# A change to a kernel

A Trainium2 kernel in Tile. Each change is traced through the code before it is run; then its result is given, and at the end why.

## The inputs

From the reference program:

~~~python
D_MODEL = 1024
BATCH = 1
SEQ = 1024
DEPTH = 2
CTX_LEN = 256
GRID_W = 64
N_MIXERS = 3
MIXER_POOL = 0
MIXER_ATTN = 1
MIXER_RET = 2
POOL_WINDOWS = (2, 4, 8, 16)
POOL_GROUP = D_MODEL // 4
ATTN_HEADS = 8
ATTN_KV_HEADS = 2
ATTN_HEAD_DIM = D_MODEL // ATTN_HEADS
ATTN_GROUP = ATTN_HEADS // ATTN_KV_HEADS
Q_BLOCK = 128
ROPE_THETA = 10000.0
RET_HEADS = 4
RET_DK = D_MODEL // RET_HEADS
RET_DV = 2 * D_MODEL // RET_HEADS
RET_CHUNK = 128
D_FF = 2816
CONV_WIDTH = 3
EPS = 1e-6
kernel_name = 'hybrid_pool_gqa_retention_convffn_dit'
_drawn_inputs = setup_inputs
def setup_inputs(seed: int = 0) -> dict:
    key = jax.random.key(seed)
    ks = jax.random.split(key, 22)
    n_pool, n_attn, n_ret = _layer_counts()
    d = D_MODEL
    def nrm(k, shape):
        return jax.random.normal(k, shape, jnp.float32)
    def w(k, shape, fan_in, gain=1.0):
        return nrm(k, shape) * (gain * fan_in ** -0.5)
    def ones_noise(k, shape):
        return 1.0 + 0.05 * nrm(k, shape)
    decay_base = jnp.asarray(np.log(2.0 ** (5 + np.arange(RET_HEADS)) - 1.0).astype(np.float32))
    return {
        'x': nrm(ks[0], (BATCH, SEQ, d)),
        'c': nrm(ks[1], (BATCH, d)),
        'ctx': nrm(ks[2], (BATCH, CTX_LEN, d)),
        'c_ctx': nrm(ks[3], (d,)),
        'ada_w': w(ks[4], (DEPTH, d, 6 * d), d, 0.5),
        'ada_b': 0.01 * nrm(ks[5], (DEPTH, 6 * d)),
        'norm_w': ones_noise(ks[6], (DEPTH, 2, d)),
        'pool_w': w(ks[7], (n_pool, 4, POOL_GROUP, POOL_GROUP), POOL_GROUP),
        'pool_b': 0.01 * nrm(ks[8], (n_pool, d)),
        'pool_scale': ones_noise(ks[9], (n_pool, d)),
        'attn_w_qkv': w(ks[10], (n_attn, d, (ATTN_HEADS + 2 * ATTN_KV_HEADS) * ATTN_HEAD_DIM), d),
        'attn_q_gain': ones_noise(ks[11], (n_attn, ATTN_HEAD_DIM)),
        'attn_k_gain': ones_noise(ks[12], (n_attn, ATTN_HEAD_DIM)),
        'attn_w_o': w(ks[13], (n_attn, ATTN_HEADS * ATTN_HEAD_DIM, d), ATTN_HEADS * ATTN_HEAD_DIM),
        'ret_w_in': w(ks[14], (n_ret, d, 2 * RET_HEADS * RET_DK + 2 * RET_HEADS * RET_DV), d),
        'ret_decay_logit': decay_base[None, None, :] + 0.1 * nrm(ks[15], (n_ret, 2, RET_HEADS)),
        'ret_gn_w': ones_noise(ks[16], (n_ret, RET_HEADS * RET_DV)),
        'ret_w_out': w(ks[17], (n_ret, RET_HEADS * RET_DV, d), RET_HEADS * RET_DV),
        'ffn_w_up': w(ks[18], (DEPTH, d, 2 * D_FF), d),
        'ffn_conv_w': w(ks[19], (DEPTH, CONV_WIDTH, 2 * D_FF), CONV_WIDTH),
        'ffn_conv_b': 0.01 * nrm(ks[20], (DEPTH, 2 * D_FF)),
        'ffn_w_down': w(ks[21], (DEPTH, D_FF, d), D_FF),
    }
def setup_inputs(seed=0):
    import zlib
    import numpy as np
    out = dict(_drawn_inputs(seed))
    spreads = {}
    factors = {'ctx': 8.0,
     'c_ctx': 3.441,
     'ada_b': 3.839,
     'pool_b': 8.0,
     'pool_scale': 3.914,
     'attn_q_gain': 8.0,
     'attn_k_gain': 8.0,
     'ffn_conv_b': 8.0}
    for name, (base, spread) in spreads.items():
        noise = np.random.default_rng([zlib.crc32(name.encode()), seed]).standard_normal(out[name].shape)
        drawn = base * np.exp(spread * noise) if base else spread * noise
        out[name] = __import__('jax').numpy.asarray(drawn.astype(out[name].dtype))
    for name, factor in factors.items():
        out[name] = (out[name] * factor).astype(out[name].dtype)
    return out
~~~

## The kernel

This version passes the check below. Parts that the changes do not touch are left out, as marked.

~~~python
from contextlib import ExitStack
import numpy as np
import concourse.bass as bass
import concourse.tile as tile
from concourse import mybir
from concourse.masks import make_identity
from concourse._compat import with_exitstack
F32 = mybir.dt.float32
F32R = mybir.dt.float32r
AF = mybir.ActivationFunctionType
ALU = mybir.AluOpType
AX = mybir.AxisListType
PSUM = bass.MemoryType.PSUM
DRAM = bass.MemoryType.DRAM
P = 128
D = 1024
KT = D // P
LAT = 1024
CTX = 256
TOK = LAT + CTX
NT = TOK // P
NLT = LAT // P
DFF = 2816
NJ = DFF // P
HEADS = 8
KVH = 2
HD = 128
EPS = 1e-6
GRID_W = 64
# ... lines 30 to 33 left out
TM = 176
# ... lines 35 to 39 left out
def _rope_table():
    pos = np.arange(LAT)
    axis = HD // 2
    inv = np.float32(ROPE_THETA) ** (-np.arange(0, axis, 2, dtype=np.float32) / np.float32(axis))
    row = (pos // GRID_W).astype(np.float32)[:, None] * inv
    col = (pos % GRID_W).astype(np.float32)[:, None] * inv
    t = np.concatenate([np.cos(row), np.cos(col), np.sin(row), np.sin(col)], axis=1)
    return np.ascontiguousarray(t.astype(np.float32))
def _band_table():
# ... lines 49 to 51 left out
    for g, w in enumerate(WINDOWS):
# ... lines 53 to 64 left out
def backbone(ctx: ExitStack, tc: tile.TileContext, io, out: bass.AP):
    nc = tc.nc
    x_in = io["x"].rearrange("b s d -> (b s) d")
    ctx_in = io["ctx"].rearrange("b s d -> (b s) d")
    ada_w = io["ada_w"]
    dram = ctx.enter_context(tc.tile_pool(name="dram", bufs=1, space=DRAM))
    x1_d = dram.tile([TOK, D], F32, name="x1_d")
    x2_d = dram.tile([LAT, D], F32, name="x2_d")
    g0_d = dram.tile([NJ, P, TOK], F32, name="g0_d")
    row_d = dram.tile([4, D], F32, name="row_d")
    nc.alloc_sbuf_tensor("arena", [P, HEAP * 256], F32)
    arena0 = nc.sbuf_base - HEAP * 1024
    cp = ctx.enter_context(tc.tile_pool(name="const", bufs=1))
    pp = ctx.enter_context(tc.tile_pool(name="psum", bufs=1, space=PSUM))
    ident = cp.tile([P, P], F32, name="ident")
    ones = cp.tile([P, 2, 32], F32, name="ones")
    c_t = cp.tile([P, KT, 32], F32, name="c_t")
    cols = cp.tile([P, 160], F32, name="cols")
    conv = [cp.tile([P, 4, 2 * NJ], F32, name=f"conv{l}") for l in range(2)]
# ... lines 84 to 91 stand in the diff
    placed = {}
    psum = pp.tile([P, 8 * 512], F32, name="psum")
    def at(kb, *shape, r=False):
        n, o = int(np.prod(shape)), int(round(kb * 1024))
        key = o, n, r
        if key not in placed:
            placed[key] = nc.alloc_sbuf_tensor_at(
                f"a{o}_{n}{'r' if r else ''}", [P, n], F32R if r else F32, offset=arena0 + o).ap()
        v = placed[key]
        if len(shape) == 2:
            v = v.rearrange("p (a b) -> p a b", b=shape[1])
        elif len(shape) == 3:
            v = v.rearrange("p (a b c) -> p a b c", b=shape[1], c=shape[2])
        return v
    class Ring:
        def __init__(self, items):
            self.items, self.n = list(items), 0
        def __call__(self):
            self.n += 1
            return self.items[(self.n - 1) % len(self.items)]
    def bank(b):
        return psum[:, b * 512 : (b + 1) * 512]
    tm_lat, tm_ctx = at(TM, NLT, D), at(TM + 4 * NLT, NT - NLT, D)
    def tm(i, *cut):
        v = tm_lat[:, i] if i < NLT else tm_ctx[:, i - NLT]
        return v[:, cut[0] : cut[1]] if cut else v
    def tm_pair(i):
        return tm_lat[:, i : i + 2] if i < NLT else tm_ctx
    make_identity(nc, ident)
# ... lines 121 to 124 left out
    nc.gpsimd.memset(c_t, 0.0)
    def split(hi, lo, src, lo_eng=None):
        nc.scalar.copy(hi, src)
        (lo_eng or nc.gpsimd).tensor_tensor(out=lo, in0=src, in1=hi.bitcast(F32), op=ALU.subtract)
    def mm3(ps, lh, ll, rh, rl, first, last, shared=False):
        nc.tensor.matmul(ps, lh, rh, start=first, stop=False, skip_group_check=shared)
        nc.tensor.matmul(ps, lh, rl, start=False, stop=False, skip_group_check=shared)
        nc.tensor.matmul(ps, ll, rh, start=False, stop=last, skip_group_check=shared)
    def rstd_a(ss, n_mean, r):
        nc.scalar.activation(r, ss, AF.Sqrt, scale=1.0 / n_mean, bias=eps)
    def rstd_b(ss, n_mean, m, r, t):
        nc.vector.tensor_scalar(out=m, in0=ss, scalar1=1.0 / n_mean, scalar2=EPS, op0=ALU.mult, op1=ALU.add)
        nc.vector.reciprocal(r, r)
        nc.vector.scalar_tensor_tensor(out=t, in0=m, scalar=-0.5, in1=r, op0=ALU.mult, op1=ALU.mult)
        nc.vector.tensor_tensor(out=t, in0=t, in1=r, op=ALU.mult)
        nc.vector.scalar_tensor_tensor(out=r, in0=t, scalar=1.5, in1=r, op0=ALU.add, op1=ALU.mult)
# ... lines 141 to 144 left out
    def on(t, *fns):
        for fn in fns:
            todo.append((t, len(todo), fn))
    raw = Ring(at(160 + 4 * q, D) for q in range(4))
    dts = [(at(10 * k, TOK, r=True), at(10 * k + 5, TOK, r=True)) for k in range(KT)]
    pwl = [(at(o, 4, 2, 256, r=True), at(o + 8, 4, 2, 256, r=True)) for o in (80, 120)]
    pwr = at(144, 4, 2, 256)
# ... lines 152 to 166 stand in the diff
        if i == 2:
            nc.sync.dma_start(bands[0], io["band"][:, 0:BAND])
            nc.sync.dma_start(edges, io["band"][:, BAND : BAND + EDGE])
        if i == 0:
            nc.sync.dma_start(rcc[0:8], io["c"].rearrange("b (k p) -> (b k) p", p=P))
            nc.sync.dma_start(rcc[8:16], io["c_ctx"].rearrange("(k p) -> k p", p=P))
# ... lines 173 to 180 stand in the diff
            nc.sync.dma_start(rc[2 * l][0:88], io["ffn_conv_w"][l, 0:2].rearrange("t (k p) -> (t k) p", p=P))
            nc.sync.dma_start(rc[2 * l + 1][0:44], io["ffn_conv_w"][l, 2].rearrange("(k p) -> k p", p=P))
            nc.sync.dma_start(rc[2 * l + 1][44:88], io["ffn_conv_b"][l].rearrange("(k p) -> k p", p=P))
        nc.sync.dma_start(gain[:, 0], io["attn_q_gain"].partition_broadcast(P).rearrange("p a b -> p (a b)"))
        nc.sync.dma_start(gain[:, 1], io["attn_k_gain"].partition_broadcast(P).rearrange("p a b -> p (a b)"))
    loads, loaded, used = [], {}, set()
# ... lines 187 to 191 left out
    def pump(key=None):
        used.add(key)
        while loads and loads[0][0] in used:
            loads.pop(0)[1]()
    def queue_ada(n, kb):
        def fn():
            u, k = units0[n // KT], n % KT
            loaded[n] = at(kb, D)
            nc.sync.dma_start(loaded[n], ada_w[0, k * P : (k + 1) * P, u * D : (u + 1) * D])
        queue(n, kb, fn)
    def pw_in():
        for g in range(4):
# ... lines 204 to 227 stand in the diff
        nc.sync.dma_start(row_d[r : r + n].rearrange("s (k p) -> (s k) p", p=P), stg[0 : n * KT])
    def row_in(dst, r):
        nc.sync.dma_start(dst, row_d[r : r + 1].partition_broadcast(P).rearrange("p a b -> p (a b)"))
    def ada_mm(n):
        wt, k, ps = loaded.pop(n), n % KT, bank(7)[:, 0:256]
        for j in range(4):
            nc.tensor.matmul(
                ps[32 * j : 32 * j + 32], c_t[:, k, :], wt[:, j * 256 : (j + 1) * 256],
                start=k == 0, stop=k == KT - 1, tile_position=(0, 32 * j))
        pump(n)
    def turned_rows(row, pt):
# ... lines 239 to 247 stand in the diff
        ptv = turned_rows(arows.pop(), pt)
        bias = adab[0][:, u * 8 : u * 8 + 8].rearrange("p (j b) -> p b j", b=2)
        for s in range(2):
            nc.vector.tensor_tensor(
                out=mod[:, 0, u, s].rearrange("p (j b) -> p b j", b=2), in0=ptv[:, :, :, s], in1=bias, op=ALU.add)
    def scale_cols(l, sub, streams):
        for s in range(streams):
            m = mod[:, l, 3 * sub + 1, s]
            nc.vector.scalar_tensor_tensor(
                out=m, in0=m, scalar=1.0, in1=normw[:, l, sub], op0=ALU.add, op1=ALU.mult)
    ss, mm_, rs, tt_ = (st[:, q, 0:NT] for q in range(4))
    def square(i, out_, on_act):
        if on_act:
            nc.scalar.activation(out_, tm(i), AF.Square, accum_out=ss[:, i : i + 1])
        else:
            nc.vector.scalar_tensor_tensor(
                out=out_, in0=tm(i), scalar=1.0, in1=tm(i), op0=ALU.mult, op1=ALU.mult, accum_out=ss[:, i : i + 1])
    def rstd_of(a, b):
        rstd_from(ss[:, a:b], D, mm_[:, a:b], rs[:, a:b], tt_[:, a:b])
    def make_bands():
        o = 0
        for v in (1, 2):
            eng = nc.vector if v == 1 else nc.gpsimd
            eng.tensor_copy(bands[v], bands[0])
            for g, w in enumerate(WINDOWS):
                n = w // 2 if v == 1 else w // 2 - 1
                q = BOFF[g] + (w // 2 - 1 if v == 1 else P)
                if n:
                    eng.tensor_copy(bands[v][:, q : q + n], edges[:, o : o + n])
                o += n
    def scale_band(i):
        v = 1 if i in (0, NLT) else 2 if i in (NLT - 1, NT - 1) else 0
        nc.vector.tensor_scalar(out=scaled[i], in0=bands[v], scalar1=rs[:, i : i + 1], scalar2=1.0,
                                op0=ALU.mult, op1=ALU.mult)
    def window(kt, o, n):
# ... lines 283 to 288 left out
        for i in tiles:
            first = i * P - w // 2 + 1
            a, b = max(first, o), min(i * P + P + w // 2, o + n)
            if a < b:
                parts.append((i, a, b, BOFF[g] - first))
        ps = one()
        for q, (i, a, b, sh) in enumerate(parts):
            nc.tensor.matmul(ps[:, a - o : b - o], tm(i, kt * P, (kt + 1) * P), scaled[i][:, a + sh : b + sh],
                             start=q == 0, stop=q == len(parts) - 1, skip_group_check=True)
        hi, lo = (d[:, o : o + n] for d in dts[kt])
        split(hi, lo, ps[:, 0:n], nc.vector)
    def fold_scale(s, kt):
        g, b = divmod(kt, 2)
        hi, lo, a = pwl[s][0][:, g, b], pwl[s][1][:, g, b], mod[:, 0, 1, s, kt : kt + 1]
        nc.scalar.activation(hi, pwr[:, g, b], AF.Copy, scale=a)
# ... lines 304 to 328 stand in the diff
        nc.vector.tensor_tensor(out=y, in0=mixps.pop(i), in1=mixrow[int(i >= NLT)], op=ALU.mult)
        eng.tensor_tensor(out=tm(i), in0=tm(i), in1=y, op=ALU.add)
    zs = at(152, KT, 32)
    def shift_a():
        nc.gpsimd.memset(zs, 0.0)
        for s in range(2):
            sh = mod[:, 0, 0, s]
            for g, w in enumerate(WINDOWS):
                k2 = slice(2 * g, 2 * g + 2)
# ... lines 338 to 355 stand in the diff
        square(i, xh2[i], True)
    def keep(i):
        nc.sync.dma_start(x1_d[i * P : (i + 1) * P], tm(i))
    def norm2(i, on_act=False):
        if on_act:
            nc.scalar.activation(xh2[i], tm(i), AF.Copy, scale=rs[:, i : i + 1])
        else:
            nc.vector.tensor_scalar(out=xh2[i], in0=tm(i), scalar1=rs[:, i : i + 1], scalar2=None, op0=ALU.mult)
    def arrive(n):
        return 20.9 + 1.46 * n + 3 * (n > KT) - 0.4 * max(0, n - 15)
    raw_kb = (160, 164, 168, 172)
    tenant.update({kb: "windows" for kb in (112, 116)})
    slots = 2 * (raw_kb + (96, 100, 104, 108)) + 2 * (raw_kb + (104, 108, 112, 116)) + 2 * raw_kb
    for n in range(5 * KT):
        queue_ada(n, slots[n])
        if n == 7:
            queue("pw", None, pw_in)
# ... lines 373 to 379 stand in the diff
    on(10.6, lambda: rstd_of(0, 4))
    on(11.9, lambda: rstd_of(4, 5))
    on(20.5, lambda: rstd_of(5, NT))
    for i in range(NT):
        on(11.2 if i < 4 else 12.6 if i == 4 else 22.5, lambda i=i: scale_band(i))
    for kt in range(KT):
        on(12.8 + 1.4 * kt, lambda kt=kt: window(kt, 0, 512))
        on(28 + 1.8 * kt, lambda kt=kt: window(kt, 512, 512))
        on(41 + 0.7 * kt, lambda kt=kt: window(kt, LAT, CTX))
    on(49, lambda: pump("windows"))
    for n in range(5 * KT):
# ... lines 391 to 409 stand in the diff
    for n, i in enumerate((0, 1, 8, 9, 2, 3, 4, 5, 6, 7)):
        t = 48 + 3.5 * n
# ... lines 412 to 427 stand in the diff
    hfr = Ring(at(120 + q, CTX) for q in range(4))
    T3 = 0.648
    def hl(kb, *shape):
        n = int(np.prod(shape)) / 256
        return at(kb, *shape, r=True), at(kb + n, *shape, r=True)
    def play(pe, acts):
        acts = sorted(acts, key=lambda a: a[0])
# ... lines 435 to 448 left out
    w_up0 = io["ffn_w_up"][0].rearrange("(k p) f -> p k f", p=P)
# ... lines 450 to 452 left out
    t_sp = [(at(o, HK, 512, r=True), lo) for o, lo in
# ... lines 454 to 460 left out
    place = {(j, op): slots[4 * j + n] for j in range(2) for n, op in enumerate(PLAIN)}
    place.update({(j, op): slots[(8 * (j - 1) + n) % 12] for j in range(2, NJ) for n, op in enumerate(OPS)})
# ... lines 463 to 468 left out
        for part in range(2):
# ... lines 470 to 472 left out
    def w0_make(j, op):
# ... lines 474 to 477 left out
        src = {"a11": a11, "a12": a12, "a21": a21, "a22": a22, "s1": sfa, "s2": sfb, "s3": sfa, "s4": sfb}[op]
# ... lines 479 to 507 left out
        ps = bank(((0, 4), (2, 6))[j][half] + o // 512)
# ... lines 509 to 514 left out
    def conv_ops(l, j, half, dst, src, n):
        cv, f = conv[l], half * NJ + j
        def ident():
            nc.scalar.activation(dst, src, AF.Identity, scale=cv[:, 1, f : f + 1], bias=cv[:, 3, f : f + 1])
        def tap(t):
            d = t - 1
            lo, hi = max(0, -d), min(n, n - d)
# ... lines 522 to 578 left out
    def turn_h2(o, kt, pt):
# ... lines 580 to 585 left out
        hi, lo = (h[:, kt] for h in h2[o])
# ... lines 587 to 592 left out
        eng = nc.vector if kt % 2 else nc.gpsimd
        eng.tensor_tensor(out=lo, in0=f, in1=hi.bitcast(F32), op=ALU.subtract)
# ... lines 595 to 612 left out
    pe, end, use = turns[:3], {}, {}
# ... lines 614 to 652 left out
    acts = [(1, lambda: rstd_of(4, NLT))] + [(2, lambda i=i: norm2(i, i > 5)) for i in range(4, NLT)]
# ... lines 654 to 755 left out
    def ada_reduce(u):
        streams = 2 if u < 2 else 1
        av = [acc_of(u, s) for s in range(streams)]
        row = av[0][:, 0:256] if u < 3 else at(136, 256)
# ... lines 760 to 768 left out
        def turn():
            ptv = turned_rows(row, small())
# ... lines 771 to 788 left out
    vlat, vc = at(TM + 32, NLT, KVH * HD), at(156, NT - NLT, KVH * HD)
# ... lines 790 to 796 left out
    def wq_split(cg, q, eng=None):
        hi, lo = (w[:, 2 * q : 2 * q + 2] for w in wq[cg])
# ... lines 799 to 807 left out
    def turn_half(i, l, sub, hf, xh, f, pt, on_act=False):
# ... lines 809 to 820 left out
    def turn_tile(i, l, sub, xh, f, hi, lo, banks, on_act=False):
        for hf in range(2):
# ... lines 823 to 832 left out
    def prep_b(i, hf, pt, on_act=False):
# ... lines 834 to 836 left out
    def prep_items(i, banks, on_act=False):
        return [(0.45, lambda hf=hf: prep_b(i, hf, banks(), on_act)) for hf in range(2)]
    mmb = Ring(bank(b) for b in (4, 0, 1, 2, 3))
    def project(i, cg, bank_=None):
        hh, hlo = h1s[i % 2]
        wh, wl = wq[cg]
        qk = qks[i % 2]
        ps = []
        def mm(k):
            if not k:
                ps.append(mmb() if bank_ is None else bank_)
            mm3(ps[0], hh[:, k], hlo[:, k], wh[:, k], wl[:, k], k == 0, k == KT - 1)
        def evac():
            if cg < 2:
                nc.scalar.copy(qk[:, 4 * cg : 4 * cg + 4].rearrange("p h d -> p (h d)"), ps[0])
            else:
                nc.scalar.copy(qk[:, HEADS:NH].rearrange("p h d -> p (h d)"), ps[0][:, 0:256])
                nc.scalar.copy(vlat[:, i] if i < NLT else vc[:, i - NLT], ps[0][:, 256:512])
        return [(T3, lambda k=k: mm(k)) for k in range(KT)] + [(0, evac)]
    def shape_qk(i, which, part):
        lat = i < NLT
        h0, h1 = (0, HEADS) if which == "q" else (HEADS, NH)
        nh = h1 - h0
        qk = qks[i % 2]
        qv, tmp = qk[:, h0:h1], (qtmp7 if i == NLT - 1 and which == "q" else qtmp)[:, h0:h1]
        h_ = hs[:, :, 2 * (i % 2) + (which == "q"), 0:nh]
        if part == 0:
            nc.scalar.activation(tmp, qv, AF.Square)
            nc.vector.tensor_reduce(out=h_[:, 0], in_=tmp, axis=AX.X, op=ALU.add)
            rstd_a(h_[:, 0], HD, h_[:, 2])
            return
        if part == 1:
            rstd_b(h_[:, 0], HD, *(h_[:, q] for q in range(1, 4)))
            (nc.gpsimd if i == NLT - 1 and which == "q" else nc.vector).tensor_tensor(out=qv, in0=qv, in1=h_[:, 2, :, None].broadcast_to([P, nh, HD]), op=ALU.mult)
        eng = nc.gpsimd if which == "q" else nc.vector
        if part == 1:
            eng.tensor_tensor(out=qv, in0=qv, in1=gain[:, int(which == "k"), None].broadcast_to([P, nh, HD]),
                              op=ALU.mult)
            return
        for op in rope_ops(i, which) if lat else ():
            op()
    def rope_ops(i, which):
        late = i == NLT - 1 and which == "q"
        dve = nc.gpsimd if late else nc.vector
        h0, h1 = (0, HEADS) if which == "q" else (HEADS, NH)
        nh = h1 - h0
        qk = qks[i % 2]
        tmp = (qtmp7 if late else qtmp)[:, h0:h1]
        eng = nc.gpsimd if which == "q" else nc.vector
        q4 = qk.rearrange("p h (a u d) -> p h a u d", a=2, u=2)[:, h0:h1]
        x1b, x2b = q4[:, :, :, 0], q4[:, :, :, 1]
        cosv, sinv = (css[i % 2][:, e, None].broadcast_to([P, nh, 64]).rearrange("p h (a d) -> p h a d", a=2)
                      for e in range(2))
        tv = tmp.rearrange("p h d -> p (h d)").rearrange("p (e h a d) -> p e h a d", e=2, a=2, d=32)
        def sines():
            eng.tensor_tensor(out=tv[:, 0], in0=x1b, in1=sinv, op=ALU.mult)
            dve.tensor_tensor(out=tv[:, 1], in0=x2b, in1=sinv, op=ALU.mult)
        def step(x, y, op):
            return lambda: dve.tensor_tensor(out=x, in0=x, in1=y, op=op)
        return [sines, step(x2b, cosv, ALU.mult), step(x1b, cosv, ALU.mult),
                step(x1b, tv[:, 1], ALU.subtract), step(x2b, tv[:, 0], ALU.add)]
    def turn_q(i, banks, halves=(0, 1)):
        for hf in halves:
            pt = banks()
            for q in range(4):
                nc.tensor.transpose(pt[:, q * P : (q + 1) * P], qks[i % 2][:, 4 * hf + q], ident)
            nc.scalar.copy(tm(i, hf * 512, (hf + 1) * 512), pt)
    def turn_k(i, pt=None):
        pt = tp() if pt is None else pt
        for q in range(KVH):
            nc.tensor.transpose(pt[:, q * P : (q + 1) * P], qks[i % 2][:, HEADS + q], ident)
        kv_ = pt[:, 0 : KVH * P].rearrange("p (h t) -> p h t", h=KVH)
        split(kth[:, :, i * P : (i + 1) * P], ktl[:, :, i * P : (i + 1) * P], kv_, nc.vector)
    nc.vector.tensor_scalar(out=gain[:, 0], in0=gain[:, 0], scalar1=HD ** -0.5, scalar2=None, op0=ALU.mult)
    def shape_acts(i, which, *times):
        return [(t, lambda p=p: shape_qk(i, which, p)) for p, t in enumerate(times[: 3 if i < NLT else 2])]
    base = span(pe)
    acts += [(made_at[last - 1] + 0.01 + 0.01 * n, lambda n=n: d0_wload(n)) for n in range(2)]
    acts += [(made_at[last] + 0.01 + 0.01 * n, lambda n=n: d0_wload(n)) for n in (2, 3)]
    acts += [(end[last, 6] + 0.01 * n, lambda n=n: d0_gload(n)) for n in range(2)]
    acts += [(end[last, 7] + 0.01 * n, lambda n=n: d0_gload(n)) for n in (2, 3)]
    t = max(end[last, 7] + 0.1, made_at[last] + 0.1)
    acts += [(t + 1.5 * n, lambda n=n: d0_next(n)) for n in range(2)]
    raw.n = 0
    acts += [(base + 0.3, lambda: row_in(g2rows[1], 1)), (base + 0.2, lambda: row_in(g2rows[0], 0))]
# ... lines 922 to 932 left out
    for g, tiles in enumerate(GROUPS0):
# ... lines 934 to 946 left out
        if g == 2:
# ... lines 948 to 950 left out
            p82, p92 = project(8, 2, bank(2)), project(9, 2, bank(3))
# ... lines 952 to 955 left out
        for a, i in enumerate(tiles):
# ... lines 957 to 963 left out
    acts += [(ta + 8 + 4.5 * n, op) for n, op in enumerate(op for u in range(3) for op in ada_ops[u])]
    acts += [(tb + 3, lambda: setattr(small, "items", [bank(4), bank(5)]))]
    acts += [(tc_ + 3, lambda: setattr(small, "items", [bank(2), bank(3)]))]
    for u, t in enumerate((tb + 12, tb + 60, tc_ + 10)):
        acts += [(t + 9 * n, fn) for n, fn in enumerate(ada_reduce(u))]
# ... lines 969 to 974 left out
    base = span(pe)
    acts += [(base + 0.5 + 1.5 * q, lambda q=q: wq_split(1, q, nc.vector if q % 2 else None)) for q in range(4)]
    acts += shape_acts(8, "k", tail + 13, tail + 15.5, 0) + [(base - 3, lambda: rope_in(0))]
    acts += shape_acts(9, "k", base + 0.3, base + 2, 0)
    for i in range(NLT - 1):
        body = project(i, 2)
        if i > 1:
            body += [(0.9, lambda i=i: turn_q(i - 2, tp))]
        if i == 0:
            body.insert(5, (0.2, lambda: turn_k(8)))
        if i:
            body += [(0.2, lambda i=i: turn_k(i - 1))]
        body += prep_items(i + 1, tp) + project(i, 0)
        if i == 0:
            body += [(0.2, lambda: turn_k(9))]
        body += project(i, 1)
        acts += [(base + 16, lambda i=i: rope_in(i + 1))]
        acts += shape_acts(i, "k", base + (7.5 if i else 5.45), base + 9.5, base + 10)
        if i + 2 < NLT:
            acts += [(base + 7.2, lambda i=i: prep_a(i + 2)), (base + 10.5, lambda i=i: prep_s(i + 2))]
        end = base + span(body)
        acts += shape_acts(i, "q", *(end + 0.1, end + 1.5, end + (13 if i < NLT - 2 else 16)))
        pe += body
        base += span(body)
    NHG = HEADS // KVH
    NU = NLT * KVH
    vh, vl = hl(0, NT, KVH * HD)
    probs = [at(o, TOK) for o in (20, 25, 148, 104, 153, 96, TM + 32, 137, 142)]
    qsp = [(at(30, NHG, P, r=True), at(109, NHG, P, r=True)), (at(TM + 37, NHG, P, r=True), at(101, NHG, P, r=True))]
    qsp1 = hl(32, NHG, P)
    pts = Ring(hl(o, 512) for o in (160, 164, 168, 172))
    ptb = Ring(bank(b) for b in (5, 6))
    woh, wol = hl(32, KT, D)
    woraw = Ring([at(132, D)])
    def q_split(u):
        i, kv = divmod(u, KVH)
        qh, ql = qsp1 if u == 1 else qsp[u % 2]
        split(qh, ql, tm(i, kv * 512, (kv + 1) * 512).rearrange("p (h t) -> p h t", h=NHG))
    def score(u, h):
# ... lines 1014 to 1017 left out
        for o, n in parts:
            mm3(psum[:, par * TOK + o : par * TOK + o + n], qh[:, h], ql[:, h],
                kth[:, kv, o : o + n], ktl[:, kv, o : o + n], True, True)
    def soft_max(u, h):
        par = h % 2
        pb, s_ = probs[(4 * u + h) % len(probs)], stt[:, 4 * (u % 2) + h]
        nc.vector.tensor_scalar(out=pb, in0=psum[:, par * TOK : (par + 1) * TOK], scalar1=-1.0, scalar2=None,
                                op0=ALU.mult, op1=ALU.min, accum_out=s_[:, 0:1])
    def soft_exp(u, h):
        pb, s_ = probs[(4 * u + h) % len(probs)], stt[:, 4 * (u % 2) + h]
        nc.scalar.activation(pb, pb, AF.Exp, scale=-1.0, bias=s_[:, 0:1], accum_out=s_[:, 1:2])
    def soft_div(u, h):
        pb, s_ = probs[(4 * u + h) % len(probs)], stt[:, 4 * (u % 2) + h]
        nc.vector.reciprocal(s_[:, 2:3], s_[:, 1:2])
        nc.gpsimd.tensor_scalar(out=pb, in0=pb, scalar1=s_[:, 2:3], scalar2=1.0, op0=ALU.mult, op1=ALU.mult)
    turned = {}
    def turn_p(n):
        u, k = divmod(n, NT)
        pt = ptb()
        for h in range(NHG):
            nc.tensor.transpose(pt[:, h * P : (h + 1) * P], probs[(4 * u + h) % len(probs)][:, k * P : (k + 1) * P], ident)
        turned[n] = pts()
        split(*turned[n], pt, nc.vector)
    def pv(n):
        u, k = divmod(n, NT)
        i, kv = divmod(u, KVH)
        ph, pl = turned.pop(n)
        mm3(bank(7), vh[:, k, kv * HD : (kv + 1) * HD], vl[:, k, kv * HD : (kv + 1) * HD], ph, pl, k == 0, k == NT - 1)
        if k == NT - 1:
            nc.scalar.copy(tm(i, kv * 512, (kv + 1) * 512), bank(7))
    wos = {}
    def wo_load(k):
        wos[k] = woraw()
        nc.sync.dma_start(wos[k], io["attn_w_o"][0, k * P : (k + 1) * P])
    def wo_split(k):
        split(woh[:, k], wol[:, k], wos.pop(k))
    def v_split(a, b, src):
        split(vh[:, a:b], vl[:, a:b], src, nc.vector)
    LOOK = 3
    TS, TT = 2.5 * T3, 0.44
    i7 = NLT - 1
    p70, p71 = project(i7, 0), project(i7, 1, bank(7))
    pe += project(i7, 2) + [(0.9, lambda: turn_q(i7 - 2, ptb)), (0.2, lambda: turn_k(i7 - 1, ptb()))] + p70 + p71[:4] + [(0.2, lambda: turn_k(i7, ptb()))] + p71[4:]
    ahead = [(0, h) for h in range(NHG)] + [(1, 0), (1, 1)]
    for n, e in enumerate(ahead):
        t = span(pe) + TS
        pe += [(TS, lambda e=e: score(*e))]
        acts += [(t - 0.1, lambda e=e: soft_max(*e))]
        if n < 5:
            acts += [(t, lambda e=e: soft_exp(*e)), (t + 2.4, lambda e=e: soft_div(*e))]
    acts += shape_acts(i7, "k", base + 5.3, base + 6.5, base + 7)
    acts += [(base + 6, lambda: q_split(0)), (base + 11.5, lambda: q_split(1)), (base + 15, lambda: v_split(0, NLT, vlat)),
             (base + 18, lambda: v_split(NLT, NT, vc)), (base + 19, lambda: shape_qk(i7, "q", 0))]
    pe += [(TT, lambda n=n: turn_p(n)) for n in range(LOOK)]
    play(pe, acts)
    osp = [hl(96, KT, P), hl(140, KT, P)]
    grow, g2r, xr = at(104, D), at(128, D), at(148, D)
    def out_split(i):
        split(*osp[i % 2], tm(i).rearrange("p (h t) -> p h t", h=KT))
    def xr_load(i):
        nc.sync.dma_start(xr, x2_d[i * P : (i + 1) * P])
    def out_begin():
        row_in(grow, 2)
# ... lines 1081 to 1084 left out
    NTOT = NU * NT
    small.items = ptb.items
    for q in range(2):
        ada_load(ADA0 + q)
    def ada_add(n):
        nc.gpsimd.tensor_tensor(out=accs[4], in0=accs[4], in1=ada_row1(n), op=ALU.add)
# ... lines 1091 to 1093 left out
    slots = [n for n in range(NT, NTOT) if n % NT in (4, 8)]
    for n, t in zip(range(ADA0, len(ada_list)), slots):
        u, k = ada_list[n]
        extra.setdefault(t, []).append(ada_ops[u][k])
        if k:
            extra.setdefault(t + 1, []).append(lambda n=n: ada_add(n))
        sums = ada_reduce(u) if k == KT - 1 else ()
        for m, fn in enumerate(sums):
            extra.setdefault(t + 5 + 5 * m, []).append(fn)
    wo_at = {2: 0, 4: 1, 6: 2, 8: 3, 10: 4, 13: 5, 14: 6, 15: 7}
    pend = [ahead[5]]
    side = {n: lambda i=i, hf=hf: turn_q(i, ptb, (hf,)) for n, i, hf in ((1, i7 - 1, 0), (3, i7 - 1, 1), (16, i7, 0), (19, i7, 1))}
    side[NTOT - NT] = out_begin
    side.update(zip((4, 6, 7, 9, 11, 13), [lambda: shape_qk(i7, "q", 1)] + rope_ops(i7, "q")))
    for n in range(NTOT):
        u, k = divmod(n, NT)
        if n + LOOK < NTOT:
            turn_p(n + LOOK)
        new = []
        if k in heads:
            h = heads[k]
            us = u + (2 if h < 2 else 1)
            if us < NU:
# ... lines 1117 to 1127 left out
        if k == 0 and u + 2 < NU:
            q_split(u + 2)
        if n in side:
            side[n]()
# ... lines 1132 to 1138 left out
    xh_ = at(132, D)
    mmb = Ring(bank(b) for b in (0, 1, 2, 3))
    tp = Ring(bank(b) for b in (4, 5, 6, 7))
    def out_half(i, half):
        oh, ol = osp[i % 2]
        ps = mmb()
        c = half * 512
        for k in range(KT):
            mm3(ps, oh[:, k], ol[:, k], woh[:, k, c : c + 512], wol[:, k, c : c + 512], k == 0, k == KT - 1)
# ... lines 1148 to 1151 left out
    def turn3(i):
        f = tm(i)
        for hf in range(2):
            turn_half(i, 1, 1, hf, xh_, f, tp())
        hi, lo = (h[:, :, (i % 4) * P : (i % 4 + 1) * P] for h in h3[i // 4 * 512])
# ... lines 1157 to 1181 left out
        for part in range(2):
# ... lines 1183 to 1209 left out
    def product(j, p):
# ... lines 1211 to 1214 left out
        ps, first = bank(banks_of(j)[p]), p in (1, 6, 3, 7)
# ... lines 1216 to 1220 left out
        ps = bank((0, 4)[half] + o // 512)
# ... lines 1222 to 1225 left out
    def up_acts(j, end):
# ... lines 1227 to 1229 left out
        def ident(half):
            f = half * NJ + j
            src = psum[:, b[1] * 512 : (b[1] + 2) * 512] if half == 0 else psum[:, 4 * 512 : 6 * 512]
            nc.scalar.activation(cs1[half], src, AF.Identity, scale=cv[:, 1, f : f + 1], bias=cv[:, 3, f : f + 1])
        def tap(half, t):
# ... lines 1235 to 1237 left out
            lo, hi = max(0, -d), min(LAT, LAT - d)
# ... lines 1239 to 1276 left out
        eng.tensor_tensor(out=tsp[m][1], in0=tfs[m], in1=tsp[m][0].bitcast(F32), op=ALU.subtract)
# ... lines 1278 to 1303 left out
    end = {}
    pe = plain(0, 0) + product(1, 1)
    pe.insert(10, (0.9, lambda: turn3(NLT - 1)))
    end[1, 1] = span(pe)
    pe += plain(1, 0)
    pe += product(1, 2)
    end[1, 2] = span(pe)
# ... lines 1311 to 1316 left out
        end[j, p] = span(pe)
    acts = [(2, lambda: w_split(1, 1)), (4, lambda: t_op(0, 0, nc.vector)), (8, lambda: w_split(1, 2))]
# ... lines 1319 to 1331 left out
        for q, which in enumerate((5, 1, 0, 2, 3, 4)):
# ... lines 1333 to 1343 left out
    x_in3, stage = Ring(at(o, D) for o in (64, 68, 72)), Ring(at(o, D) for o in (76, 80, 84))
# ... lines 1345 to 1376 left out
    base = span(pe)
# ... lines 1378 to 1413 left out
def kernel(**inputs):
# ... lines 1415 to 1420 left out
    arrays, io = {}, {}
    for name, a in given.items():
        arrays[f"in_{name}_dram"] = a
        io[name] = nc.dram_tensor(f"in_{name}_dram", a.shape, mybir.dt.from_np(a.dtype), kind="ExternalInput").ap()
# ... lines 1425 to 1429 left out
~~~

## The check

Each version is built for the chip and then run in the instruction-level simulator with its race detector on. The run must end, and the outputs must be finite and agree with the reference within bounds. A version can fail by a data race, a semaphore race, a deadlock, NaN or inf, wrong values, a read of memory that it has not written, or a refusal by the build. The simulator fills memory that was never written with NaN and refuses most reads of bytes that still belong to an earlier tile. Tile gives a tile its slot at its first write; tiles of one tag take their slots in the order in which the code first writes them, while other ready work may be reordered; a deadlock over slots is found when the kernel is built.

## Change 1, to the kernel above

~~~diff
--- before.py
+++ after.py
@@ -84,8 +84,8 @@
     gain = cp.tile([P, 2, HD], F32, name="gain")
     mod = cp.tile([P, 2, 6, 2, KT], F32, name="mod")
     eps = cp.tile([P, 1], F32, name="eps")
-    mixa = cp.tile([P, 2, KT], F32, name="mixa")
-    mixb = cp.tile([P, 2, KT], F32, name="mixb")
+    pick = cp.tile([P, 2, 4], F32R, name="pick")
+    part = cp.tile([P, 6], F32, name="part")
     st = cp.tile([P, 4, 16], F32, name="st")
     hs = cp.tile([P, 4, 4, 8], F32, name="hs")
     stt = cp.tile([P, 8, 4], F32, name="stt")
@@ -152,15 +152,30 @@
     bands = [at(112 + 2.125 * v, BAND) for v in range(3)]
     scaled = [at(112 + 2.125 * (3 + i), BAND) for i in range(NT)]
     edges = at(139.75, EDGE)
-    ones_t, stage, rcc, r0 = (at(156 + 0.5 * q, P) for q in range(4))
+    rcc, r0 = (at(157 + 0.5 * q, P) for q in range(2))
+    gateb, gates, poolb = (at(153 + q, 256) for q in range(3))
     r1, rc = at(152, P), [at(152.5 + 0.5 * q, P) for q in range(4)]
-    arow0, shrow = Ring(at(158 + q, 256) for q in range(2)), at(154.5, 256)
+    arow0 = Ring(at(158 + q, 256) for q in range(2))
     mixrow = [at(96 + 4 * s, D) for s in range(2)]
     brow = [at(144 + 4 * s, D) for s in range(2)]
     xh2 = [at(o, D) for o in (112, 116, 124, 100, 96, 136, 140, 148, 104, 108)]
     ys = Ring(at(o, D) for o in (140, 136))
     one = Ring(bank(b) for b in range(7))
-    nc.gpsimd.memset(ones_t, 1.0)
+    idg = ident.rearrange("p (g r) -> p r g", g=4)
+    for q in range(2):
+        nc.vector.tensor_tensor(out=pick[:, q], in0=idg[:, q], in1=idg[:, 2 + q], op=ALU.add)
+    nc.vector.tensor_reduce(out=part[:, 0:4], in_=idg[:, 0:4], axis=AX.X, op=ALU.add)
+    nc.vector.tensor_tensor(out=part[:, 4:5], in0=part[:, 2:3], in1=part[:, 3:4], op=ALU.add)
+    nc.vector.tensor_tensor(out=part[:, 5:6], in0=part[:, 0:1], in1=part[:, 1:2], op=ALU.add)
+    nc.vector.tensor_tensor(out=part[:, 5:6], in0=part[:, 5:6], in1=part[:, 4:5], op=ALU.subtract)
+    def row_parts(x, hi, y, to):
+        nc.scalar.copy(hi, x)
+        nc.vector.tensor_scalar(out=y, in0=hi.bitcast(F32), scalar1=part[:, 5:6], scalar2=None, op0=ALU.mult)
+        nc.vector.scalar_tensor_tensor(out=to, in0=x, scalar=part[:, 4:5], in1=y, op0=ALU.mult, op1=ALU.add)
+    def row_mm(ps, src, s, first, groups=range(4)):
+        for g in groups:
+            nc.tensor.matmul(ps[:, g * 256 : (g + 1) * 256], pick[:, s, g : g + 1].broadcast_to([P, P]), src,
+                             start=first, stop=True)
     for i in range(NT):
         src = x_in[i * P : (i + 1) * P] if i < NLT else ctx_in[(i - NLT) * P : (i - NLT + 1) * P]
         nc.sync.dma_start(tm(i), src)
@@ -173,8 +188,10 @@
     def rows_load():
         nc.sync.dma_start(r0[0:48], ada_b_rows(io, 0))
         nc.sync.dma_start(r0[48:80], io["norm_w"].rearrange("l s (k p) -> (l s k) p", p=P))
-        nc.sync.dma_start(r0[80:88], io["pool_b"].rearrange("l (k p) -> (l k) p", p=P))
-        nc.sync.dma_start(r0[88:96], io["pool_scale"].rearrange("l (k p) -> (l k) p", p=P))
+        for dst, src, c in ((gateb, io["ada_b"], 2 * D), (gates, io["pool_scale"], 0), (poolb, io["pool_b"], 0)):
+            for g in range(4):
+                row = src[0:1, c + g * 256 : c + (g + 1) * 256]
+                nc.sync.dma_start(dst[32 * g : 32 * g + 32], row.partition_broadcast(32).rearrange("p a b -> p (a b)"))
     def rows_load2():
         nc.sync.dma_start(r1[0:48], ada_b_rows(io, 1))
         for l in range(2):
@@ -204,24 +221,21 @@
             nc.sync.dma_start(pwr[:, g], io["pool_w"][0, g].rearrange("(k p) c -> p k c", p=P))
     adab = [cols[:, 16:64], cols[:, 112:160]]
     normw = cols[:, 64:96].rearrange("p (l s k) -> p l s k", l=2, s=2)
-    poolb = cols[:, 96:104]
-    poolscale = cols[:, 104:112]
     def rows_in(src, a, b):
         pt, n = one(), b - a
         nc.tensor.transpose(pt[:, 0:n], src[0:n], ident[0:n, 0:n])
         nc.vector.tensor_copy(cols[:, a:b], pt[:, 0:n])
     def silu_c():
-        nc.scalar.activation(c_t[:, :, 0], cols[:, 0:8], AF.Silu)
-        nc.scalar.activation(c_t[:, :, 1], cols[:, 8:16], AF.Silu)
+        for q in range(4):
+            nc.scalar.activation(c_t[:, :, q], cols[:, 8 * (q % 2) : 8 * (q % 2) + 8], AF.Silu)
     def rows_in2():
         pt = bank(6)
         nc.tensor.transpose(pt[:, 0:48], r1[0:48], ident[0:48, 0:48])
-        nc.vector.tensor_copy(cols[:, 112:160], pt[:, 0:48])
+        for q in range(4):
+            nc.tensor.transpose(pt[:, 64 + 88 * q : 152 + 88 * q], rc[q][0:88], ident[0:88, 0:88])
+        nc.scalar.copy(cols[:, 112:160], pt[:, 0:48])
         for l in range(2):
-            pt = bank(6)
-            nc.tensor.transpose(pt[:, 0:88], rc[2 * l][0:88], ident[0:88, 0:88])
-            nc.tensor.transpose(pt[:, 88:176], rc[2 * l + 1][0:88], ident[0:88, 0:88])
-            nc.vector.tensor_copy(conv[l], pt[:, 0:176].rearrange("p (t k) -> p t k", t=4))
+            nc.scalar.copy(conv[l], pt[:, 64 + 176 * l : 240 + 176 * l].rearrange("p (t k) -> p t k", t=4))
     def to_row(src, n, r, ps, stg):
         nc.tensor.transpose(ps[0 : n * KT, 0:P], src, ident)
         nc.vector.tensor_copy(stg[0 : n * KT], ps[0 : n * KT, 0:P])
@@ -239,9 +253,12 @@
         for b in range(2):
             nc.tensor.transpose(pt[:, b * P : (b + 1) * P], row[:, b * P : (b + 1) * P], ident)
         return pt[:, 0:256].rearrange("p (b j r) -> p b j r", b=2, j=4)
-    def ada_row(row=None):
+    def ada_row(row=None, on_act=False):
         row = arow0() if row is None else row
-        nc.vector.tensor_copy(row, bank(7)[:, 0:256])
+        if on_act:
+            nc.scalar.copy(row, bank(7)[:, 0:256])
+        else:
+            nc.vector.tensor_copy(row, bank(7)[:, 0:256])
         arows.append(row)
     arows = []
     def ada_turn(u, pt):
@@ -304,25 +321,28 @@
         nc.vector.scalar_tensor_tensor(out=lo, in0=pwr[:, g, b], scalar=a, in1=hi.bitcast(F32),
                                        op0=ALU.mult, op1=ALU.subtract)
     pairs = Ring(psum[:, q * D : (q + 1) * D] for q in range(2))
-    def mix_cols():
-        for s in range(2):
-            nc.vector.tensor_tensor(out=mixa[:, s], in0=mod[:, 0, 2, s], in1=poolscale, op=ALU.mult)
-    def spread(dst, col):
-        y = ys()
-        nc.vector.tensor_tensor(
-            out=y.rearrange("p (k c) -> p k c", k=KT), in0=ident[:, None].broadcast_to([P, KT, P]),
-            in1=col[:, :, None].broadcast_to([P, KT, P]), op=ALU.mult)
+    gate_t, bias_t = at(143, 256, r=True), at(128, 256, r=True)
+    def gate_rows():
+        x = at(140, 256)
+        nc.vector.tensor_tensor(out=x, in0=bank(7)[:, 0:256], in1=gateb, op=ALU.add)
+        nc.vector.tensor_tensor(out=x, in0=x, in1=gates, op=ALU.mult)
+        row_parts(x, at(141, 256, r=True), at(142, 256), gate_t)
+    def gate_in(s):
+        row_mm(psum[:, 4 * 512 : 6 * 512], gate_t, s, True)
         for c, b in ((0, 4), (512, 5)):
-            nc.tensor.matmul(bank(b), ones_t, y[:, c : c + 512], start=True, stop=True)
-            nc.scalar.copy(dst[:, c : c + 512], bank(b))
+            nc.scalar.copy(mixrow[s][:, c : c + 512], bank(b))
     def mix(i):
         s = int(i >= NLT)
         ps = pairs()
         for g in range(4):
             for b in range(2):
                 hi, lo = (d[:, i * P : (i + 1) * P] for d in dts[2 * g + b])
-                mm3(ps[:, g * 256 : (g + 1) * 256], hi, lo, pwl[s][0][:, g, b], pwl[s][1][:, g, b], b == 0, b == 1)
+                mm3(ps[:, g * 256 : (g + 1) * 256], hi, lo, pwl[s][0][:, g, b], pwl[s][1][:, g, b], b == 0,
+                    b == 1 and i in EARLY)
+            if i not in EARLY:
+                row_mm(ps, bias_t, s, False, (g,))
         mixps[i] = ps
+    EARLY = (0, 1, 8, 9)
     mixps = {}
     def mix_out(i, eng):
         y = ys()
@@ -338,18 +358,19 @@
                 nc.vector.tensor_scalar(out=zs[:, k2, s], in0=sh[:, k2], scalar1=float(w), scalar2=1.0 / w,
                                         op0=ALU.mult, op1=ALU.mult)
             nc.vector.tensor_tensor(out=zs[:, :, s], in0=zs[:, :, s], in1=sh, op=ALU.subtract)
+        nc.vector.tensor_copy(zs[:, :, 2:4], zs[:, :, 0:2])
     def shift_b(ps):
         for b in range(2):
             for g in range(4):
                 nc.tensor.matmul(ps[32 * g : 32 * g + 32, 0:256], zs[:, 2 * g + b], pwr[:, g, b],
                                  start=b == 0, stop=b == 1, tile_position=(0, 32 * g))
-        nc.vector.tensor_copy(shrow, ps[:, 0:256])
-    def shift_c(ps):
-        ptv = turned_rows(shrow, ps)
-        for s in range(2):
-            m = mixb[:, s].rearrange("p (g b) -> p b g", b=2)
-            nc.vector.tensor_tensor(out=m, in0=ptv[:, :, :, s], in1=poolb.rearrange("p (g b) -> p b g", b=2), op=ALU.add)
-            nc.vector.tensor_tensor(out=mixb[:, s], in0=mixb[:, s], in1=mixa[:, s], op=ALU.mult)
+        x = at(131, 256)
+        nc.vector.tensor_tensor(out=x, in0=ps[:, 0:256], in1=poolb, op=ALU.add)
+        row_parts(x, at(129, 256, r=True), at(130, 256), bias_t)
+    def bias_in(s):
+        ps = psum[:, 4 * 512 : 6 * 512]
+        row_mm(ps, bias_t, s, True)
+        nc.vector.tensor_tensor(out=brow[s], in0=ps, in1=mixrow[s], op=ALU.mult)
     def add_bias(i, eng):
         eng.tensor_tensor(out=tm(i), in0=tm(i), in1=brow[int(i >= NLT)], op=ALU.add)
     def square2(i):
@@ -373,7 +394,7 @@
     rows_load()
     on(3.4, lambda: rows_in(rcc, 0, 16), silu_c, lambda: nc.scalar.activation(tt_[:, 0:1], c_t[:, 0, 0:1], AF.Sqrt, scale=0.0, bias=eps))
     on(7, make_bands)
-    on(25, lambda: rows_in(r0, 16, 112))
+    on(25, lambda: rows_in(r0, 16, 96))
     junk = Ring(at(64 + 4 * q, D) for q in range(4))
     for i in range(NT):
         on(4 + 1.46 * i + 0.8 * (i > 2), lambda i=i: square(i, junk(), i % 2 == 0))
@@ -391,19 +412,20 @@
         on(arrive(n), lambda n=n: ada_mm(n))
     for q, u in enumerate(units0[:5]):
         t = arrive(KT * q + 7) + 0.1
-        on(t, ada_row)
+        if u == 2:
+            on(t, gate_rows)
+            on(t + 1.3, *(lambda s=s: gate_in(s) for s in range(2)))
+            continue
+        on(t, lambda q=q: ada_row(on_act=q > 2))
         on(t + 1.3, lambda u=u, q=q: ada_turn(u, bank(6)))
     on(arrive(7) + 1.5, lambda: scale_cols(0, 0, 2))
     for s in range(2):
         for kt in range(KT):
             on((33.5, 50)[s] + 0.4 * kt, lambda s=s, kt=kt: fold_scale(s, kt))
-    t = arrive(15) + 1.5
-    on(t, mix_cols, *(lambda s=s: spread(mixrow[s], mixa[:, s]) for s in range(2)))
     t = arrive(23) + 1.5
     on(t, shift_a)
     on(t + 2, lambda: shift_b(bank(6)))
-    on(t + 4, lambda: shift_c(bank(6)))
-    on(t + 6, *(lambda s=s: spread(brow[s], mixb[:, s]) for s in range(2)))
+    on(t + 4, *(lambda s=s: bias_in(s) for s in range(2)))
     on(t + 8, rows_load2)
     on(72, rows_in2)
     on(arrive(31) + 1.5, lambda: scale_cols(0, 1, 2))
@@ -412,16 +434,14 @@
         on(t, lambda i=i: mix(i))
         t = max(t + 3, 53 + 2.4 * n)
         on(t, lambda i=i: mix_out(i, nc.gpsimd))
-    for n, i in enumerate((8, 9, 0, 1, 2, 3, 4, 5, 6, 7)):
-        t = max(54.5 + 3.5 * n, 70 + 1.2 * n)
-        on(t, lambda i=i: add_bias(i, nc.vector), lambda i=i: keep(i))
-        on(t + 2 if n < 6 else 92, lambda i=i: square2(i))
-        if n < 2:
-            on(76, lambda i=i: norm2(i, True))
-        elif n < 6:
-            on(80, lambda i=i: norm2(i))
-    on(75.5, lambda: rstd_of(8, 10))
-    on(79.5, lambda: rstd_of(0, 4))
+        if i not in EARLY:
+            on(t + 0.1, lambda i=i: square2(i), lambda i=i: keep(i))
+    for n, i in enumerate((8, 9, 0, 1)):
+        on(70 + 0.3 * n, lambda i=i: add_bias(i, nc.vector), lambda i=i: keep(i), lambda i=i: square2(i))
+    on(71.5, lambda: rstd_of(8, 10))
+    on(71.6, lambda: norm2(8, True), lambda: norm2(9, True))
+    on(73, lambda: rstd_of(0, 4))
+    on(73.1, *(lambda i=i: norm2(i, True) for i in range(4)))
     h2 = {0: (at(0, KT, 512, r=True), at(16, KT, 512, r=True)),
           512: (at(32, KT, 512, r=True), at(48, KT, 512, r=True)),
           LAT: (at(64, KT, CTX, r=True), at(72, KT, CTX, r=True))}
~~~

### Trace

**Step 1. Inventory, in diff order.**
- Const pool: `mixa`, `mixb` out; `pick` [P,2,4] F32R and `part` [P,6] in.
- Arena: `ones_t`, `stage`, `shrow` go. `gateb`, `gates`, `poolb` at KB 153, 154, 155. `pick`/`part` are built from `ident`; new `row_parts`, `row_mm`.
- `rows_load`: twelve broadcast loads of 32 partitions each.
- `silu_c` fills c_t columns 0..3. `rows_in2` uses bank 6 columns 0..415, with ACT copies.
- `ada_row` gains `on_act`.
- `gate_rows`/`gate_in` replace `mix_cols`/`spread`: KB 140..144, bank 7, banks 4 and 5. `bias_t` at KB 128.
- `mix` adds a bias matmul for tiles outside `EARLY`.
- `shift_a` copies columns 2:4; `shift_b` writes KB 128..132; `bias_in` uses banks 4, 5 and `brow`.
- Schedule: `r0` ends at 96; `square2`/`keep` move to just after `mix_out` for tiles 2..7.

**Step 2. Are `pick` and `part` right?** `idg[:, q]` holds ident columns 32g+q, so `pick[p,q,g]` is 1 at p = 32g+q and 32g+2+q. `part[:, r]` is 1 where p%32 = r. Column 4 marks rows 2 and 3; column 5 is +1 on rows 0, 1 and -1 on rows 2, 3. `row_parts` yields hi on rows 0, 1 and x-hi on rows 2, 3. A sum by `pick[:, s, g]` gives hi+lo of stream s, provided rows 2, 3 repeat rows 0, 1. The four activations with `q % 2`, and `zs[:, :, 2:4]` copied from 0:2, supply that. The arithmetic holds.

**Step 3. PSUM groups.** In `mix`, group g issues start at b=0, then b=1, then `row_mm(..., False, (g,))`, before g+1 starts in the same bank. The Trainium skill's PSUM page says a first_mm clears the bank's bits but not its data. Group g is complete by then, so its sum stands. `gate_in` has each 256-column group finished by a single matmul, which is safe in the same way. `rows_in2` reaches 64+88*4 = 416 of 512 columns.

**Step 4. Gate rows.** `gate_rows` runs at arrive(15)+0.1 = 45.8+0.1 = 45.9, assuming unit 2 is second, as the old `mix_cols` time implies. x, hi, y and `gate_t` occupy KB 140..144. `scaled` ends at 112+2.125*13 = 139.625 and `edges` sits at 139.75, below 140. `ys` first writes at mix_out, 53. `gateb` and `gates` are overwritten by `rows_load2` only at about 63.8. No clash here.

**Step 5. Who owns KB 128..132 when `shift_b` writes?** `pwl` for o=120 is hi at 120 and lo at `at(o + 8, 4, 2, 256, r=True)`, thus 8 KB at 128..136. That is the context stream's low weights, read by `mix(8)` and `mix(9)`. arrive(23) = 20.9+33.58+3-3.2 = 54.28, so t = 55.78 and `shift_b` is at 57.78. `mix` times are 48, 51.5, 55, 58.5 for tiles 0, 1, 8, 9. `mix(9)` at 58.5 comes after `shift_b`. It reads `pwl[1][1][:, g, b]` at KB 128+2g+b: for g=0, 1 these are now `bias_t`, hi, y and x. The hi and x regions hold `poolb` on ordinary partitions, near 0.08, against weights near 1/16. These are finite wrong low weights of full weight size. The runner of `todo` is left out; the `(t, len(todo), fn)` entries are keyed by time, and the fold of `s=1` at 50 precedes both. Any ordering by recorded dependencies preserves this emission order rather than repairing it.

**Step 6. Where do the moved squares write?** The old code put `square2` of tiles 4..7 at 92. The new one runs it at `t + 0.1` after each `mix_out`, into `xh2[i]` with bases 112, 116, 124, 100, 96, 136, 140, 148, 104, 108.
- Tile 2: mix_out at max(65, 62.6) = 65; square into 124..128. That is `pwl[1]` hi, already dead. Fine.
- Tile 3: mix_out 68.5, square 68.6 into 100..104, which is `mixrow[1]`. Its last readers are `mix_out(9)` at 61.5 and `bias_in(1)` at 59.8. Fine.
- Tile 4: n=6, mix 69, mix_out 72, square 72.1 into 96..100, which is `mixrow[0] = at(96, D)`.
- Tile 5: n=7, mix 72.5, mix_out 75.5, reads `in1=mixrow[int(i >= NLT)]`, that is `mixrow[0]`.
Does anything refill the row first? `gate_in` runs only at about 47.2, so nothing printed does. Tiles 5, 6 and 7 (mix_out 75.5, 79, 82.5) multiply their pooled result by the squares of tile 4 instead of gate times scale. `brow[0]` at 144 is no substitute; those tiles do not use it.

**Step 7. Would this be a race instead?** The overlaps are between arena views at fixed addresses. The passing kernel already reuses bytes so (`brow` over `pwr` at 144..152), ordered in emission order. The new accesses are then ordered too, only with wrong contents. All these bytes are written, so no NaN fill is read; squares of activations are finite.

**Step 8. Remaining places.** `shift_b` and `fold_scale` (last at 52.8) finish with `pwr` before `bias_in` writes `brow` at 59.8. `zs` at 152..153 is read before `rows_load2` at 63.8. `poolb` at 155..156 is intact at 57.78. `row_mm` has F32R on both sides and a step-0 stationary operand; the Trainium skill does not say such a step is refused. `mix(9)` reads an F32R view of bytes that x wrote as F32; whether the build checks that across views is not printed. `for part in range(2)` sits at eight spaces with its header left out, so it decides nothing. No use of `stage` before its later rebinding is printed.

**Step 9. Weighing.** Two overwrites follow from printed times and addresses. The stronger hits latent tiles 5..7: their gate row becomes squares, a change of order one in the residual stream. The other damages context tile 9, which feeds attention keys and values. Both are finite and occur on every schedule that respects emission order. The forecast is a run that ends with finite outputs far outside the bounds. A build refusal over F32R operands is the lesser chance.

Verdict before the run: it gives wrong values (chance of passing: 4 in 100).

### Result

The version read memory that it had not written, or went out of bounds.

~~~text
RuntimeError: Attempt to read data for sbuf tensor a131072_2048r_116 (id: 46) accessed memory that's potentially conflicting with
  - a131072_256r_176 (line 98, id: 86)
~~~

## Trying a fix

Step 5 found it: `a131072_2048r` is the low half of `pwl[1]`, `a131072_256r` is `bias_t`, both at KB 128. `shift_b` at 57.78 must follow `mix(9)` at 58.5. Step 6's `mixrow[0]` overwrite needs another square output; ys buffer `xh2[6]` serves.

~~~diff
--- before.py
+++ after.py
@@ -375,5 +375,5 @@
         eng.tensor_tensor(out=tm(i), in0=tm(i), in1=brow[int(i >= NLT)], op=ALU.add)
     def square2(i):
-        square(i, xh2[i], True)
+        square(i, xh2[6 if i == 4 else i], True)
     def keep(i):
         nc.sync.dma_start(x1_d[i * P : (i + 1) * P], tm(i))
@@ -425,5 +425,5 @@
     t = arrive(23) + 1.5
     on(t, shift_a)
-    on(t + 2, lambda: shift_b(bank(6)))
+    on(t + 3, lambda: shift_b(bank(6)))
     on(t + 4, *(lambda s=s: bias_in(s) for s in range(2)))
     on(t + 8, rows_load2)
~~~

`shift_b` moves to 58.78, after the last read of `pwl[1]` at 58.5 and before `bias_in` at 59.78 and `rows_load2` at 63.78. Tile 4's squares go to KB 140 at 72.1, where only `mix_out(6)` writes next, at 79, so `mixrow[0]` survives. No new bytes are taken. The risk is a left-out load that claims KB 128 before `mix(7)` at 79.5, or a later fault that the first one hid. Chance of passing: 80 in 100.

The patched version passed the check.

The run confirms both moves together: the refused read is gone and the outputs agree, though the patched version was not run on a chip. Neither line was tested alone, so the need for the `xh2[6]` hunk rests on the code. The patch cures the fault and keeps the whole change. `shift_b` is queued one unit later, 0.28 behind `mix(9)`, with `bias_in` unmoved. That order rests on the left-out runner of `todo`, which is taken to play its entries by time. No other printed place needs mending.

## Why change 1 failed

The message decides the case: the read through the low weights' name is refused because another tensor, `bias_t`, has taken over its bytes. The message names no instruction; by the printed times the reader is `mix(9)`, the only printed read of those weights after `shift_b`. Before the change, `shift_b` wrote in SBUF only `shrow` at KB 154.5 and `spread` used the ys buffers at KB 140 and 136, so nothing wrote into the low weights while they were live. A chip would be harmed too: in emission order, bias values enter the context tile's matmuls as low weights.

The trace in hindsight. Step 5 found the right bytes, times and reader. Step 7 went wrong with "ordered too, only with wrong contents": it tested only for NaN fill and assumed that a finite overwrite passes silently. The check also refuses bytes that another tensor has taken over. `brow` over `pwr` was no counterexample, because the printed reads of `pwr` end before `brow` is written.

The key in `at`, `key = o, n, r`, separates the two findings. `bias_t` and the low weights differ in n, so they are different tensors and the reader is refused. In step 6, `mixrow[0]` and `xh2[4]` are both `at(96, D)`, one tensor, so that overwrite alone would probably show only as wrong values (not run). It is also met later, at `mix_out(5)` at 75.5. Step 9 ranked it as the stronger fault, although the question was which comes first. Its forecast of a run that ends with finite outputs was false: the read in `mix(9)` stops the run before any output is compared.

The patched version removes the second fault with `xh2[6 if i == 4 else i]`. The square lands in the ys buffer that tile 4's own `mix_out` has just used.

To carry over. When a change places a new fixed-address view over an old one, compare the new writer's time with the old name's last read. If a read of the overwritten bytes through the old name follows, with no write of them through that name in between, and the two views are different tensors, expect this checker, which refuses most such reads, to refuse it before any values are compared; if they share one key, expect wrong values.
